# A change to a kernel

A Trainium2 kernel in raw Bass. Each change is traced through the code before it is run; then its result is given, and at the end why.

## The inputs

From the reference program:

~~~python
D_MODEL = 1024
BATCH = 1
SEQ = 256
DEPTH = 1
ATT_HEADS = 8
ATT_KV_HEADS = 2
ATT_HEAD_DIM = 64
ATT_GROUP = ATT_HEADS // ATT_KV_HEADS
WINDOW = 128
ATT_BLOCK = 128
RET_HEADS = 4
RET_KEY_DIM = 128
RET_VAL_DIM = 256
RET_CHUNK = 128
D_FF = -(-8 * D_MODEL // (3 * 256)) * 256
EPS = 1e-6
ATT_Q_W = ATT_HEADS * ATT_HEAD_DIM
ATT_KV_W = ATT_KV_HEADS * ATT_HEAD_DIM
RET_QK_W = RET_HEADS * RET_KEY_DIM
RET_V_W = RET_HEADS * RET_VAL_DIM
IN_WIDTHS = (ATT_Q_W, ATT_KV_W, ATT_KV_W, RET_QK_W, RET_QK_W, RET_V_W, RET_V_W, D_MODEL, D_MODEL)
D_IN = sum(IN_WIDTHS)
CHUNK = 64
MIX_A_WIDTH = D_MODEL // 2
MIX_B_WIDTH = D_MODEL - MIX_A_WIDTH
A_GROUPS = 8
A_GROUP_DIM = MIX_A_WIDTH // A_GROUPS
A_BLOCK = 128
B_HEADS = 8
B_HEAD_DIM = MIX_B_WIDTH // B_HEADS
B_LEFT_CHUNKS = 8
B_BAND = (B_LEFT_CHUNKS + 1) * CHUNK
REL_CLIP = 128
PEER_HEADS = 8
PEER_NKEYS = 128
PEER_EXPERTS = PEER_NKEYS * PEER_NKEYS
PEER_QDIM = 256
PEER_HALF = PEER_QDIM // 2
PEER_TOPK = 16
def setup_inputs(seed=0):
    out = dict(first_inputs(seed))
    for name, value in second_inputs(seed + 1).items():
        if name != "x":
            out[name + "_2"] = value
    return out
def setup_inputs(seed=0):
    import zlib
    import numpy as np
    out = dict(_drawn_inputs(seed))
    spreads = {}
    factors = {'norm_mix': 3.041,
     'att_sinks': 9.862,
     'ret_gn_gain': 6.869,
     'norm_ffn': 3.694,
     'ln_mix_g_2': 3.991,
     'gmlp_norm_g_2': 20.04,
     'q_norm_g_2': 8.0,
     'k_norm_g_2': 8.0,
     'rel_bias_2': 22.477,
     'ln_ffn_g_2': 64.0,
     'gmlp_b_s_2': 3.485}
    for name, (base, spread) in spreads.items():
        noise = np.random.default_rng([zlib.crc32(name.encode()), seed]).standard_normal(out[name].shape)
        drawn = base * np.exp(spread * noise) if base else spread * noise
        out[name] = __import__('jax').numpy.asarray(drawn.astype(out[name].dtype))
    for name, factor in factors.items():
        out[name] = (out[name] * factor).astype(out[name].dtype)
    return out
~~~

## The kernel

This version passes the check below. Parts that the changes do not touch are left out, as marked.

~~~python
import math
from contextlib import ExitStack
import concourse.bass as bass
from concourse import mybir
def two_block_kernel(
    nc, x, x_t, w_in, att_sinks, w_att_o, w_ret_o, w_out, norm_ffn, w_gate, w_up, w_down,
    final_norm, seam_cols, w_in_2, gmlp_norm_g_2, gmlp_ws_t, rel_bias_2,
    w_out_2, ln_ffn_g_2, peer_w_query_2, peer_keys_t, peer_uv, out,
):
    f32, f32r, u32 = mybir.dt.float32, mybir.dt.float32r, mybir.dt.uint32
    ALU, ACT, AX = mybir.AluOpType, mybir.ActivationFunctionType, mybir.AxisListType
    ds = bass.ds
    P = 128
    S, D = x.shape[1], x.shape[2]
    TB = S // P
    KD = D // P
# ... lines 17 to 24 left out
    NKEYS, TOPK, PEER_HEADS = 128, 16, 8
    HP = 2 * PEER_HEADS
    REL = rel_bias_2.shape[2]
    CHUNK = 512
# ... lines 29 to 38 left out
    def numbered(*groups):
        at, first = 0, {}
        for name, count in groups:
            first[name] = at
            at += count
# ... lines 44 to 66 stand in the diff
    PROBS_AT = {(b, h0 + h): 4 * n + h * (b + 1) for n, (b, h0, hn) in enumerate(SCORE_JOBS) for h in range(hn)}
    G_RET, G_BS, G_Q, G_K, G_MIX, G_COLS = 0, 8, 16, 17, 18, 32
    SC_MIX, SC_AQ, SC_FFN, SC_FINAL, SC_IN2, SC_PEER, SC_COLS = 0, 2, 4, 6, 8, 10, 12
    SCALES = numbered(("norm1", 1), ("norm2", 2), ("final", 1), ("norm4", 2))
# ... lines 71 to 76 left out
    with ctx:
        def sb(name, shape, dt=f32):
            return ctx.enter_context(nc.sbuf_tensor(name, shape, dt))
        def sem(name):
            return ctx.enter_context(nc.semaphore(name))
        RAW, BIG, ARENA = 4 * 2048, TB * IN1 + 512, 12288
        AT_RAW = 0
        AT_BIG = AT_RAW + RAW
        AT_ARENA = AT_BIG + BIG
# ... lines 86 to 90 left out
        AT_HT = AT_X + TB * D
        SLAB = AT_HT + 2 * KD * S
        slab_at = nc.sbuf_base + (-nc.sbuf_base) % 32
        ctx.enter_context(nc.sbuf_tensor("slab", [P, SLAB], f32))
        def at(name, offset, shape, dt=f32):
            return nc.alloc_sbuf_tensor_at(name, shape, dt, offset=slab_at + 4 * offset)
        x_sb = at("x_sb", AT_X, [P, TB, D])
        hT = [at("hT_hi", AT_HT, [P, KD, S], f32r), at("hT_lo", AT_HT + KD * S, [P, KD, S], f32r)]
        mix_whole, norm_whole = at("mix_whole", AT_HT, [P, KD, S]), at("norm_whole", AT_HT + KD * S, [P, KD, S])
# ... lines 100 to 108 left out
        query_raw = [[at(f"query{n}_{q}", query_at[n][q], [P, 2, CHUNK]) for q in range(4)] for n in range(4)]
# ... lines 110 to 125 left out
        ret_qk = at("ret_qk", AT_ARENA + 8704, [P, RH, 2, S])
        attT = [at("attT_hi", AT_ARENA + 10752, [P, 4, S], f32r), at("attT_lo", AT_ARENA, [P, 4, S], f32r)]
        ret_s = xn[:, 0, :].rearrange("p (h c i) -> p h c i", h=RH, c=TB)
        state = xn[:, 1, :].rearrange("p (h v) -> p h v", h=RH)
        ffT = [at("ffT_hi", AT_ARENA, [P, 22, S], f32r), at("ffT_lo", AT_ARENA + 22 * S, [P, 22, S], f32r)]
        ff_rows = xn[:, 0, :].rearrange("p (a b n) -> p a b n", a=2, b=TB)
# ... lines 132 to 138 stand in the diff
        ident = sb("ident", [P, P])
        scales = sb("scales", [P, SC_COLS])
        xT = xn[:].rearrange("p a b -> p (a b)").rearrange("p (k t) -> p k t", k=KD)
# ... lines 142 to 166 left out
        T = AT_BIG + 8192
        tk_work = at("tk_work", T, [P, 2 * P])
        tk_rest = at("tk_rest", T + 256, [P, 2 * P])
        cand = at("cand", T + 512, [P, TOPK * TOPK])
        cand_rest = at("cand_rest", T + 768, [P, TOPK * TOPK])
        hit = at("hit", T + 1024, [P, TOPK, TOPK])
# ... lines 173 to 179 stand in the diff
        pos = at("pos", T + 1408, [P, TOPK], u32)
        pos_ij = at("pos_ij", T + 1424, [P, 2, TOPK], u32)
        second = at("second", T + 1520, [P, 4])
        picked = at("picked", T + 1488, [P, 2, TOPK])
        ROW = AT_BIG + 11776
        best = [sb("best0", [P, TOPK]), at("best1", ROW, [P, TOPK])]
        g_exp, g_soft, hid, hid_g, wgt = [[at(f"{name}{i}", ROW + TOPK * (1 + 2 * n + i), [P, TOPK]) for i in range(2)]
                                          for n, name in enumerate(("g_exp", "g_soft", "hid", "hid_g", "wgt"))]
        neg_best, g_sum = [[at(f"{name}{i}", ROW + 256 + 16 * n + 8 * i, [P, 1]) for i in range(2)] for n, name in enumerate(("neg_best", "g_sum"))]
        g_inv = at("g_inv", ROW + 288, [P, 1])
        gemm = [ctx.enter_context(nc.psum_tensor(f"gemm{i}", [P, CHUNK], f32)) for i in range(4)]
        trb = [ctx.enter_context(nc.psum_tensor(f"trb{i}", [P, CHUNK], f32)) for i in range(2)]
        mmb = [ctx.enter_context(nc.psum_tensor(f"mmb{i}", [P, CHUNK], f32)) for i in range(2)]
# ... lines 193 to 200 left out
        xt_hi, xt_split, scale_ready, ws_masked = sem("xt_hi"), sem("xt_split"), sem("scale_ready"), sem("ws_masked")
# ... lines 202 to 204 left out
        query_landed = [[sem(f"query_landed{n}_{q}") for q in range(4)] for n in range(4)]
        left_filled, right_filled, query_filled = sem("left_filled"), sem("right_filled"), sem("query_filled")
        w_used = sem("w_used")
        g_filled = [sem("g_filled0"), sem("g_filled1")]
        g_free = [sem(f"g_free{i}") for i in range(4)]
        tr_hi = sem("tr_hi")
        tr_filled = sem("tr_filled")
        tr_out = [sem("tr_out0"), sem("tr_out1")]
        mm_filled = sem("mm_filled")
        mm_out = [sem("mm_out0"), sem("mm_out1")]
# ... lines 215 to 226 left out
        expert_ready, best_ready, gexp_done = sem("expert_ready"), sem("best_ready"), sem("gexp_done")
        row_free, row_dotted = sem("row_free"), sem("row_dotted")
        row_landed = [sem(f"row_landed{i}") for i in range(RING)]
        keys_landed = sem("keys_landed")
        v_landed, last_left_landed = [sem("v_landed0"), sem("v_landed1")], sem("last_left_landed")
# ... lines 232 to 234 left out
        dve_held, pool_held = sem("dve_held"), sem("pool_held")
        dve_step, pool_step = sem("dve_step"), sem("pool_step")
        class Steps:
            def __init__(self, engine, own):
                self.engine, self.own, self.n = engine, own, 0
            def put(self, ins):
                ins.then_inc(self.own, 1)
                self.n = self.n + 1
            def settle(self):
                self.engine.wait_ge(self.own, self.n)
# ... lines 245 to 255 left out
        def first_raw(k):
            return raw[:, 0, k // 4, (k % 4) * CHUNK:(k % 4 + 1) * CHUNK]
        block = ctx.enter_context(nc.Block())
# ... lines 259 to 265 stand in the diff
        IN2_COLS = [D, D + CHUNK, HALF, 2 * D, 0]
        @block.sync
        def _(sp):
            def load_x(b):
                sp.dma_start(x_sb[:, b, :], x[0, b * P:(b + 1) * P, :]).then_inc(x_landed[b], 16)
            def load_xt(piece, k, n):
                cols = slice(G_COLS + k * S if k else 0, G_COLS + (k + n) * S)
                sp.dma_start(gains_xT[:, cols], x_t[:, cols]).then_inc(xt_landed[piece], 16)
            def load_first(k):
                sp.dma_start(first_raw(k), w_in[0, k * P:(k + 1) * P, 0:CHUNK]).then_inc(first_landed[k], 16)
# ... lines 276 to 282 left out
            def half_free(c, half):
                if not (isinstance(c, int) and c < 2):
                    sp.wait_ge(lo_ready, (c - 2) * 4 + (2 * half + 2))
# ... lines 286 to 291 left out
            def load_ff(c, par, at):
                for half in range(2):
                    half_free(c, half)
                    dst = raw[:, par, half, :].rearrange("p (k n) -> p k n", k=KD // 2)
# ... lines 296 to 331 left out
            def load_query(n, q):
                sp.dma_start(query_raw[n][q][:], peer_w_query_2[0].rearrange("(k p) n -> p k n", p=P)[:, 2 * q:2 * q + 2, n * CHUNK:(n + 1) * CHUNK]
                             ).then_inc(query_landed[n][q], 16)
            sp.wait_ge(rel_stored, 16)
            for half in (1, 0):
                load_out(left_raw, half, 0, left_landed)
            sp.wait_ge(lo_ready, 4 * (C_U - 1) + 4)
            for half in (1, 0):
                load_out(right_raw, half, 1, right_landed)
            for q in range(4):
                sp.wait_ge(lo_ready, 4 * C_U + q + 1)
                load_query(0, q)
            sp.wait_ge(tr_filled, TR["qk_band"] + 4)
            for q in (0, 1):
                load_query(1, q)
            sp.wait_ge(tr_filled, TR["p_0"] + 2)
            load_query(1, 2)
            sp.wait_ge(mm_filled, MM["s_band"] + 6)
            for q in range(4):
                load_query(2, q)
            sp.wait_ge(mm_filled, MM["gate"] + 2)
            load_query(1, 3)
            for n in (4, 5):
                sp.wait_ge(mm_out[(MM["s_band"] + n) % 2], (MM["s_band"] + n) // 2 + 1)
# ... lines 356 to 361 stand in the diff
                    sp.wait_ge(out_ready, 2)
                else:
                    sp.wait_ge(left_out, 1)
                sp.dma_start(out[0, P:2 * P, n * CHUNK:(n + 1) * CHUNK], xn[:, 1, n * CHUNK:(n + 1) * CHUNK]).then_inc(stored, 16)
            sp.wait_ge(stored, 16 * 3)
        @block.gpsimd
        def _(pool):
# ... lines 369 to 448 left out
        def _(act):
# ... lines 450 to 461 left out
            def squares(b, half, spill=None):
                cols = slice(half * CHUNK, (half + 1) * CHUNK)
                nc.scalar.activation(junk[:, 4 + 2 * b + half, :] if spill is None else spill, x_sb[:, b, cols], ACT.Square, scale=D ** -0.5,
                                     accum_out=ss[:, 2 * b + half:2 * b + half + 1]).then_inc(squared, 1)
            def scale_of(at):
                return lambda b: scales[:, at + b:at + b + 1]
            def scaled(name, n):
                act.wait_ge(scale_ready, SCALES[name] + n)
            def residual_in(c, b):
                act.wait_ge(g_free[2 * (c % 2) + b], c // 2 + 1)
            def root_of(name, b):
                act.wait_ge(var_ready, RS[name] + b + 1)
                nc.scalar.activation(sd[:, b:b + 1], var[:, b:b + 1], ACT.Sqrt).then_inc(sd_ready, 1)
# ... lines 475 to 477 left out
            def tile_out(c, par, b, dst, func=ACT.Copy, scale=1.0, width=CHUNK):
                act.wait_ge(g_filled[b], c + 1)
                nc.scalar.activation(dst, gemm[2 * par + b][:, 0:width], func, scale=scale).then_inc(g_free[2 * par + b], 1)
            def pairs_out(c, par, dst, scale):
                for b in range(TB):
                    act.wait_ge(g_filled[b], c + 1)
                    nc.scalar.activation(dst(b).rearrange("p (i g d) -> p g i d", i=PAIRS, g=2),
                                         gemm[2 * par + b][:].rearrange("p (g i d) -> p g i d", g=2, i=PAIRS), ACT.Copy,
                                         scale=scale(b)).then_inc(g_free[2 * par + b], 1)
            def chunk_out(c, par, dst, func=ACT.Copy, scale=1.0, width=CHUNK):
                for b in range(TB):
                    tile_out(c, par, b, dst(b), func, scale(b), width)
            def softmax_exp(first, b, heads=range(HEADS)):
                act.wait_ge(max_ready, first + b + 1)
                for h in heads:
                    nc.scalar.activation(probs_of[b][:, h, :], probs_of[b][:, h, :], ACT.Exp, bias=neg_mx[:, b, h:h + 1],
                                         accum_out=den[:, b, h:h + 1]).then_inc(exp_done, 1)
# ... lines 495 to 503 stand in the diff
                    t = TR[name] + n
                    act.wait_ge(tr_filled, t + 1)
                    if gain is None:
                        nc.scalar.activation(dst[:, 4 * half:4 * half + 4, b * P:(b + 1) * P],
                                             trb[t % 2][:].rearrange("p (k t) -> p k t", k=4), ACT.Copy).then_inc(tr_hi, 1)
                    else:
                        for k in range(4):
                            ins = nc.scalar.activation(dst[:, 4 * half + k, b * P:(b + 1) * P], trb[t % 2][:, k * P:(k + 1) * P], ACT.Copy,
                                                       scale=gains[:, gain + 4 * half + k:gain + 4 * half + k + 1])
                        ins.then_inc(tr_hi, 1)
            def values_whole(b):
                m = MM[f"o_band_{b}"]
                act.wait_ge(g_filled[b], C_U + 1)
                act.wait_ge(mm_filled, m + 1)
                nc.scalar.activation(mix_whole[:, 4:8, b * P:(b + 1) * P], mmb[m % 2][:].rearrange("p (k t) -> p k t", k=4), ACT.Copy).then_inc(mm_out[m % 2], 1)
# ... lines 519 to 522 left out
            def right_piece_whole(piece):
                t = TR["norm4_10"] + piece
                act.wait_ge(tr_filled, t + 1)
                nc.scalar.activation(norm_whole[:, 4 + 2 * piece:6 + 2 * piece, 0:P], trb[t % 2][:, 0:2 * P].rearrange("p (k t) -> p k t", k=2),
                                     ACT.Copy).then_inc(tr_out[t % 2], 1)
            def late_squares(b, half):
                bank, count = RESIDUAL_BANK[b, half]
# ... lines 530 to 667 left out
            def squares_of(b, half, at, ready, count):
                act.wait_ge(ready, count)
                nc.scalar.activation(junk[:, at + 2 * b + half, :], x_sb[:, b, half * CHUNK:(half + 1) * CHUNK], ACT.Square,
                                     scale=D ** -0.5, accum_out=ss[:, at + 2 * b + half:at + 2 * b + half + 1]).then_inc(squared, 1)
# ... lines 672 to 741 left out
            right_piece_whole(0)
            late_squares(0, 1)
            right_piece_whole(1)
# ... lines 745 to 786 stand in the diff
                act.wait_ge(soft_ready, n + 1)
                for k in range(TOPK):
                    if k == TOPK - 2 and exp_next:
                        best_exp(n + 1, 1 - par)
                    act.wait_ge(row_dotted, n * TOPK + (k + 1))
                    nc.scalar.activation(hid_g[par][:, k:k + 1], hid[par][:, k:k + 1], ACT.Gelu_apprx_tanh,
                                         scale=1.0 if scaled_rows else query_scale(0)).then_inc(gelu_done, 1)
                    act.wait_ge(gelu_done, n * TOPK + (k + 1))
                    nc.scalar.activation(wgt[par][:, k:k + 1], hid_g[par][:, k:k + 1], ACT.Copy, scale=g_soft[par][:, k:k + 1]).then_inc(wgt_done, 1)
                    act.wait_ge(wgt_done, n * TOPK + (k + 1))
                    nc.scalar.activation(diag[k % RING][:], ident[:], ACT.Copy, scale=wgt[par][:, k:k + 1]).then_inc(diag_ready, 1)
# ... lines 798 to 805 stand in the diff
            def squared_half(half):
# ... lines 807 to 819 stand in the diff
            weigh(TB * PEER_HEADS - 1, 1, exp_next=False)
            act.wait_ge(half_added, 1)
            nc.scalar.activation(xn[:, 1, 0:CHUNK], gemm[1][:], ACT.Copy).then_inc(left_out, 1)
        @block.vector
        def _(dve):
# ... lines 825 to 834 left out
            def lo_columns(name, jobs=range(4), gain=None):
                for n in jobs:
# ... lines 837 to 839 left out
                    if gain is None:
                        V.tensor_tensor(hT[1][:, 4 * half:4 * half + 4, b * P:(b + 1) * P], trb[t % 2][:].rearrange("p (k t) -> p k t", k=4),
                                        hT[0][:, 4 * half:4 * half + 4, b * P:(b + 1) * P].bitcast(f32), ALU.subtract).then_inc(tr_out[t % 2], 1)
                    else:
                        for k in range(4):
                            g = gain + 4 * half + k
                            ins = V.scalar_tensor_tensor(out=hT[1][:, 4 * half + k, b * P:(b + 1) * P], in0=trb[t % 2][:, k * P:(k + 1) * P],
# ... lines 847 to 852 left out
            def inverse_root(at, width, job, dst=None, done=None):
# ... lines 854 to 862 left out
                ins = V.tensor_tensor(r if dst is None else dst, r, t, ALU.mult)
# ... lines 864 to 873 left out
            def gained(b, half, row):
                cols = slice(half * CHUNK, (half + 1) * CHUNK)
                V.tensor_tensor(xn[:, b, cols], x_sb[:, b, cols], row[:, cols], ALU.mult).then_inc(normed, 1)
            for q in range(4):
# ... lines 878 to 881 left out
                for k in (2 * q, 2 * q + 1):
                    dve.wait_ge(first_k_hi, k + 1)
                    ins = V.tensor_tensor(first_part_of(w_split[1], k), first_raw(k), first_part_of(w_split[0], k).bitcast(f32), ALU.subtract)
# ... lines 885 to 913 left out
            def alibi_scores(jobs):
                for n in jobs:
# ... lines 916 to 918 left out
                    for h in range(hn):
                        ins = V.scalar_tensor_tensor(out=probs_of[b][:, h0 + h, :], in0=neg_dist[:, 2 * P - w:2 * P], scalar=slopes[h0 + h],
# ... lines 921 to 1198 left out
            def gate_out(n):
                m = MM["gate"] + n
                dve.wait_ge(mm_filled, MM["gate"] + 2)
                for b in range(TB):
                    ins = V.tensor_tensor(proj2[:, b, HALF + 4 * n * HD:HALF + 4 * (n + 1) * HD].rearrange("p (g c) -> p g c", g=4),
# ... lines 1204 to 1214 left out
            def out2_row(b, half):
                bank, count = RESIDUAL_BANK[b, half]
# ... lines 1217 to 1222 left out
            def right_pieces():
                for piece, bank in enumerate((0, 3)):
                    dve.wait_ge(right_filled, piece + 1)
                    cols = slice(CHUNK + piece * HEAD_Q, CHUNK + (piece + 1) * HEAD_Q)
# ... lines 1227 to 1255 left out
            def selection(n, par, scores=(), in_place=False):
                halves = [slice(a * P, (a + 1) * P) for a in range(2)]
# ... lines 1258 to 1305 left out
            def experts_of(par, lo, hi, side=TOPK):
# ... lines 1307 to 1309 left out
                me.put(V.tensor_scalar(pos_ij[:, 0, r], pos[:, r], 4 if side == TOPK else 3, None, ALU.logical_shift_right))
                me.link(V.tensor_scalar(pos_ij[:, 1, r], pos[:, r], side - 1, None, ALU.bitwise_and))
                me.link(V.tensor_tensor(both, iota16[:, c].unsqueeze(1).unsqueeze(1).to_broadcast(shape), pos_ij[:, :, r].unsqueeze(3).to_broadcast(shape), ALU.is_equal))
                me.link(V.tensor_tensor(both, both, tk_ix[:, :, c].unsqueeze(2).to_broadcast(shape), ALU.mult))
# ... lines 1314 to 1332 stand in the diff
                return V.tensor_tensor(out.rearrange("p (i j) -> p i j", i=n), tk_top[:, 0, 0:n].unsqueeze(2).to_broadcast([P, n, n]),
                                       tk_top[:, 1, 0:n].unsqueeze(1).to_broadcast([P, n, n]), ALU.add)
            def first_eight():
                me.settle()
                V.scalar_tensor_tensor(out=expert[0][:, 0:1], in0=tk_ix[:, 0, 0:1], scalar=float(NKEYS), in1=tk_ix[:, 1, 0:1],
# ... lines 1338 to 1343 left out
                dve.sem_inc(dve_held, 1)
# ... lines 1345 to 1348 left out
                dve.sem_inc(dve_held, 1)
                V.scalar_tensor_tensor(out=expert[0][:, 1:2], in0=second[:, 3:4], scalar=second[:, 2:3], in1=second[:, 0:1],
                                       op0=ALU.mult, op1=ALU.add).then_inc(expert_ready, 1)
                me.link(V.max_index(pos[:, 0:EIGHT], best[0][:, 0:EIGHT], corner))
                experts_of(0, 2, EIGHT, side=EIGHT)
# ... lines 1354 to 1363 stand in the diff
                me.put(V.tensor_copy(cand[:].rearrange("p (i j) -> p i j", i=TOPK)[:, 0:EIGHT, 0:EIGHT], corner_rest.rearrange("p (i j) -> p i j", i=EIGHT)))
            def second_eight():
                me.settle()
# ... lines 1367 to 1373 stand in the diff
                for k in rows:
                    dve.wait_ge(row_landed[k % RING], n * 32 + 16 * (k // RING + 1))
                    u_row = uv_ring[k % RING][:, 0:D]
                    V.tensor_tensor_reduce(out=u_row, in0=u_row, in1=source, scale=1.0, scalar=0.0, op0=ALU.mult,
                                           op1=ALU.add, accum_out=hid[par][:, k:k + 1]).then_inc(row_dotted, 1)
            def soft(n, par):
                dve.wait_ge(gexp_done, n + 1)
                me.link(V.reciprocal(g_inv[:], g_sum[par][:]))
                V.tensor_scalar(g_soft[par][:], g_exp[par][:], g_inv[:], None, ALU.mult).then_inc(soft_ready, 1)
# ... lines 1383 to 1392 left out
            def first_tile_out():
                dve.wait_ge(row_free, RING + ROWS)
                for n in range(2):
                    cols = slice(n * CHUNK, (n + 1) * CHUNK)
                    ins = V.tensor_tensor(xn[:, 0, cols], gemm[2 * n][:], x_sb[:, 0, cols], ALU.add)
# ... lines 1398 to 1400 left out
            def last_tile_out():
                right = x_sb[:, 1, CHUNK:D]
                def weighed(k):
                    dve.wait_ge(wgt_done, (TB * PEER_HEADS - 1) * TOPK + k + 1)
                    dve.wait_ge(v_landed[k - APART], 16)
                    return dict(in0=uv_ring[k % RING][:, D + CHUNK:2 * D], scalar=wgt[1][:, k:k + 1], in1=right, op0=ALU.mult, op1=ALU.add)
                me.link(V.scalar_tensor_tensor(out=right, **weighed(APART)))
                dve.wait_ge(row_free, RING + 2 * ROWS - 2)
                me.link(V.tensor_tensor(right, gemm[3][:], right, ALU.add))
# ... lines 1410 to 1416 stand in the diff
            whole_grid()
            gated(1)
            second_eight()
# ... lines 1420 to 1430 left out
            dve.wait_ge(scale_ready, SCALES["norm4"] + 2)
# ... lines 1432 to 1451 left out
        def _(pe):
# ... lines 1453 to 1456 left out
            def mm_bank(n):
                if n >= 2:
                    pe.wait_ge(mm_out[n % 2], n // 2)
                return mmb[n % 2]
            def tr_ready(n):
                pe.wait_ge(tr_out[n % 2], n // 2 + 1)
            def mm_ready(n):
                pe.wait_ge(mm_out[n % 2], n // 2 + 1)
            def turn(n, sources, rows=P):
                bank = tr_bank(n)
                for i, src in enumerate(sources):
                    last = nc.tensor.transpose(bank[0:rows, i * P:i * P + src.shape[0]], src, ident[0:src.shape[0], 0:src.shape[0]])
                last.then_inc(tr_filled, 1)
            def three(bank, act_k, w, b, first, last):
                cols = slice(b * P, (b + 1) * P)
# ... lines 1472 to 1726 left out
            def gate():
# ... lines 1728 to 1751 left out
            def whole_product(bank, columns, w, q, b, first, final):
                for j in range(2):
                    last = nc.tensor.matmul(bank, columns[:, 2 * q + j, b * P:(b + 1) * P], w[:, j, :], start=(q == first and j == 0), stop=(q == final and j == 1))
                return last
# ... lines 1756 to 1760 left out
            def out_part(half, q, b):
                bank, count = RESIDUAL_BANK[b, half]
                if q % 2 == 0:
                    pe.wait_ge((left_landed, right_landed)[half][q // 2], 16)
                if q == 2:
                    pe.wait_ge(g_free[bank], count - 1)
# ... lines 1767 to 1772 left out
            def right_piece(piece, quarters):
                cols = slice(piece * HEAD_Q, (piece + 1) * HEAD_Q)
                for q in quarters:
                    if piece == 0 and q % 2 == 0:
                        pe.wait_ge(right_landed[q // 2], 16)
                    if q == 2:
                        pe.wait_ge(g_free[3 * piece], FREED + 1 - piece)
                    mixed_ready(q, 0)
                    last = whole_product(gemm[3 * piece][:, 0:HEAD_Q], mix_whole, right_raw[:, q, :, cols], q, 0, 2, 1)
                if q == 1:
                    last.then_inc(right_filled, 1)
# ... lines 1784 to 1832 stand in the diff
            u_part(0, 0)
            turn_band_probs((0, 1))
# ... lines 1835 to 1847 left out
            right_piece(1, (2, 3, 0, 1))
            right_piece_columns(0)
            first_part(0)
# ... lines 1851 to 1870 stand in the diff
                for k in range(first, first + rows):
                    pe.wait_ge(diag_ready, i * rows + (b * ROWS + (k + 1 if rows == TOPK else at + k - first + 1)))
                    last_head = end and b == TB - 1
                    if last_head and k >= APART:
                        pe.wait_ge(last_left_landed if k == TOPK - 1 else v_landed[0], 16)
                    for n in range(1 if last_head and k >= APART else 2):
                        last_row = (APART - 1 if n else TOPK - 1) if last_head else TOPK - 1
                        last = nc.tensor.matmul(gemm[b + 2 * n][:], diag[k % RING][:], uv_ring[k % RING][:, D + n * CHUNK:D + (n + 1) * CHUNK],
                                                start=(begin and k == 0 and (b == 0 or n == 1)), stop=(end and k == last_row))
                    last.then_inc(half_added if last_head and k == TOPK - 1 else row_free, 1)
                    if k in after:
                        after[k]()
            def part(n, q, b):
                return lambda: query_part(n, q, b)
            def right(q):
# ... lines 1886 to 1909 stand in the diff
                add_rows(1, i, rows=RING, at=RING)
            add_rows(1, 0, end=True, first=RING, rows=RING, at=ROWS - RING)
NAMES = ["x", "x_t", "w_in", "att_sinks", "w_att_o", "w_ret_o", "w_out", "norm_ffn", "w_gate", "w_up", "w_down",
# ... lines 1913 to 1938 left out
~~~

## The check

Each version is built for the chip and then run in the instruction-level simulator with its race detector on. The run must end, and the outputs must be finite and agree with the reference within bounds. A version can fail by a data race, a semaphore race, a deadlock, NaN or inf, wrong values, a read of memory that it has not written, or a refusal by the build. The simulator fills memory that was never written with NaN and refuses most reads of bytes that still belong to an earlier tile.

## Change 1, to the kernel above

~~~diff
--- before.py
+++ after.py
@@ -44,23 +44,23 @@
         return first
     TR = numbered(("q_att", 2), ("k_att", 1), ("ret_qk", 4), ("p_att", 6),
                   ("ret", 4), ("merged", 4), ("norm2", 4), ("ff", 11), ("norm3", 4),
-                  ("qk_band", 4), ("p_0", 2), ("mixed_00", 1), ("norm4_00", 1), ("norm4_10", 2), ("first_q", 1),
-                  ("p_1a", 2), ("p_1b", 2), ("second_q", 1), ("mixed_01", 1), ("q_1_0", 1), ("norm4_01", 1), ("norm4_11", 1),
-                  ("q_2_0", 1), ("q_3_0", 1), ("q_1_1", 1), ("q_0_1", 1), ("q_2_1", 1), ("q_3_1", 1))
+                  ("qk_band", 4), ("p_0", 2), ("mixed_00", 1), ("norm4_00", 1), ("norm4_10", 2),
+                  ("p_1a", 2), ("p_1b", 2), ("mixed_01", 1), ("norm4_01", 1), ("norm4_11", 1))
     P_BAND = [TR["p_0"], TR["p_0"] + 1, TR["p_1a"], TR["p_1a"] + 1, TR["p_1b"], TR["p_1b"] + 1]
     SPLIT = numbered(("att", 2), ("ret", 4), ("merged", 4), ("norm2", 4), ("ff", 11), ("norm3", 4))
     MM = numbered(("s_att", 6), ("ret_s", 4), ("o_att", 2), ("ret_state", 2), ("ret_o", 4),
-                  ("s_band", 6), ("o_band_0", 1), ("gate", 2), ("first_s", 1), ("o_band_1", 1), ("second_s", 1),
+                  ("s_band", 6), ("o_band_0", 1), ("gate", 2), ("first_s", 2), ("o_band_1", 1), ("second_s", 1),
                   ("s_1_0", 1), ("s_2_0", 1), ("s_3_0", 1), ("s_1_1", 1), ("s_0_1", 1), ("s_2_1", 1), ("s_3_1", 1))
     RS = numbered(("norm1", 1), ("ret", 1), ("norm2", 2), ("final", 2), ("band", 1), ("gate", 1), ("norm4", 2))
     NORM = numbered(("norm2", 1), ("norm3", 1), ("norm4", 1))
     HEAD_Q = CHUNK // 2
+    BLOCKS = CHUNK // P
     C_U = C_IN2 + 4
     FREED = (C_IN2 + 3) // 2 + 1
     RESIDUAL_BANK = {(0, 0): (2, FREED + 1), (0, 1): (3, FREED + 1), (1, 0): (3, FREED + 2), (1, 1): (3, FREED + 3)}
-    QUERY_BANK = {(1, 0): (1, FREED + 1), (2, 0): (1, FREED + 2), (3, 0): (3, FREED + 3), (1, 1): (1, FREED + 3), (0, 1): (3, FREED + 4),
-                  (2, 1): (1, FREED + 4), (3, 1): (3, FREED + 5)}
-    QUERY_FILLED = {job: n + 3 for n, job in enumerate(QUERY_BANK)}
+    QUERY_BANK = {(1, 0): (1, FREED + 2), (2, 0): (1, FREED + 3), (3, 0): (3, FREED + 3), (1, 1): (1, FREED + 4), (0, 1): (3, FREED + 4),
+                  (2, 1): (1, FREED + 5), (3, 1): (3, FREED + 5)}
+    QUERY_FILLED = {job: n + 4 for n, job in enumerate(QUERY_BANK)}
     SCORE_JOBS = [(0, 0, 4), (0, 4, 4), (1, 0, 2), (1, 4, 2), (1, 2, 2), (1, 6, 2)]
     PAIRS = HEADS // 2
     FIRST_HEADS, LAST_HEADS = (0, 1, 4, 5), (2, 3, 6, 7)
@@ -132,7 +132,6 @@
         ff_silu = xn[:, 1, :].rearrange("p (a b n) -> p a b n", a=2, b=TB)
         kT2 = at("kT2", AT_ARENA + 8192, [P, PAIRS, S])
         sq = at("sq", AT_ARENA + 10240, [P, 2, TB, HALF])
-        qp = at("qp", AT_ARENA + 5120, [P, TB, CHUNK])
         qpT = at("qpT", AT_BIG, [P, 4, S])
         keys_t = at("keys_t", AT_ARENA + 10240, [P, HP, P])
         peer_sc = at("peer_sc", AT_BIG + 1536, [P, TB * PEER_HEADS, 2 * P])
@@ -173,7 +172,7 @@
         hits = at("hits", T + 768, [P, 2, TOPK, TOPK])
         expert = [at(f"expert{i}", T + 1280 + TOPK * i, [P, TOPK], u32) for i in range(2)]
         diag = [at(f"diag{i}", (T + 1536 if i < 4 else AT_EXTRA) + P * (i % 4), [P, P]) for i in range(RING)]
-        first_row = at("first_row", T + 1536, [P, 2 * P])
+        second_t = at("second_t", T + 1536, [P, 2, P])
         first_t = at("first_t", T + 1792, [P, 2, P])
         tk_top = at("tk_top", T + 1312, [P, 2, TOPK])
         tk_ix = at("tk_ix", T + 1344, [P, 2, TOPK], u32)
@@ -259,7 +258,6 @@
         def landed(c):
             ffn_so_far = len([k for k in range(C_FF, C_DOWN) if k % 2 == c % 2 and k <= c])
             return 16 * (c // 2 + 1) + 16 * ffn_so_far
-        FIRST_COLS, SECOND_COLS = slice(0, HEAD_Q), slice(HEAD_Q, CHUNK)
         def job_of(name, n):
             return (n % 2, n // 2) if name in NORM else (n // 2, n % 2)
         SQUARES = numbered(("norm1", 4), ("norm2", 4), ("final", 8), ("gate", 2), ("norm4", 4))
@@ -356,6 +354,9 @@
             for q in range(4):
                 load_query(3, q)
             sp.wait_ge(out_ready, 1)
+            for k in range(2):
+                sp.wait_ge(v_landed[k], 16)
+            sp.wait_ge(last_left_landed, 16)
             sp.dma_start(out[0, 0:P, :], xn[:, 0, :]).then_inc(stored, 16)
             for n in (1, 0):
                 if n == 1:
@@ -495,9 +496,9 @@
             def tr_out_copy(n, dst, rows=P, scale=1.0, tiles=4):
                 act.wait_ge(tr_filled, n + 1)
                 nc.scalar.activation(dst, trb[n % 2][0:rows, :].rearrange("p (k t) -> p k t", k=tiles), ACT.Copy, scale=scale).then_inc(tr_out[n % 2], 1)
-            def mm_out_copy(n, dst):
+            def mm_out_copy(n, dst, scale=1.0):
                 act.wait_ge(mm_filled, n + 1)
-                nc.scalar.activation(dst, mmb[n % 2][:], ACT.Copy).then_inc(mm_out[n % 2], 1)
+                nc.scalar.activation(dst, mmb[n % 2][:], ACT.Copy, scale=scale).then_inc(mm_out[n % 2], 1)
             def hi_columns(name, jobs=range(4), dst=hT[0], gain=None):
                 for n in jobs:
                     half, b = job_of(name, n)
@@ -745,42 +746,37 @@
             root_of("norm4", 0)
             def query_scale(b):
                 return scales[:, SC_PEER + b:SC_PEER + b + 1]
-            def half_query_out(filled, cols):
-                act.wait_ge(query_filled, filled)
-                nc.scalar.activation(first_row[:], gemm[2][:, cols], ACT.Copy, scale=query_scale(0)).then_inc(g_free[2], 1)
-            def half_query_columns(name):
-                t = TR[name]
-                act.wait_ge(tr_filled, t + 1)
-                nc.scalar.activation(first_t[:], trb[t % 2][:, 0:2 * P].rearrange("p (k t) -> p k t", k=2), ACT.Copy).then_inc(tr_out[t % 2], 1)
+            def first_block_out():
+                act.wait_ge(query_filled, 1)
+                nc.scalar.activation(first_t[:, 0, :], gemm[2][:, 0:P], ACT.Copy).then_inc(g_free[2], 1)
+            def second_blocks_out():
+                act.wait_ge(query_filled, 3)
+                nc.scalar.activation(second_t[:], gemm[1][:, 0:2 * P].rearrange("p (k t) -> p k t", k=2), ACT.Copy).then_inc(g_free[1], 1)
             def second_scores():
                 m = MM["second_s"]
                 act.wait_ge(mm_filled, m + 1)
-                nc.scalar.activation(tk_work[:], mmb[m % 2][:, 0:2 * P], ACT.Copy).then_inc(mm_out[m % 2], 1)
-            def queries_out(n, b):
-                scaled("norm4", b + 1)
+                nc.scalar.activation(tk_work[:], mmb[m % 2][:, 0:2 * P], ACT.Copy, scale=query_scale(0)).then_inc(mm_out[m % 2], 1)
+            def query_columns(n, b):
                 act.wait_ge(query_filled, QUERY_FILLED[n, b])
                 bank = QUERY_BANK[n, b][0]
-                nc.scalar.activation(qp[:, b, :], gemm[bank][:], ACT.Copy, scale=query_scale(b)).then_inc(g_free[bank], 1)
-            def query_columns(n, b):
-                tr_out_copy(TR[f"q_{n}_{b}"], qpT[:, :, b * P:(b + 1) * P])
+                nc.scalar.activation(qpT[:, :, b * P:(b + 1) * P], gemm[bank][:].rearrange("p (k t) -> p k t", k=BLOCKS), ACT.Copy).then_inc(g_free[bank], 1)
             def scores_out(n, b):
                 at = PEER_HEADS * b + 2 * n
-                mm_out_copy(MM[f"s_{n}_{b}"], peer_sc[:, at:at + 2, :].rearrange("p n k -> p (n k)"))
-            def best_exp(n, par):
+                scaled("norm4", b + 1)
+                mm_out_copy(MM[f"s_{n}_{b}"], peer_sc[:, at:at + 2, :].rearrange("p n k -> p (n k)"), scale=query_scale(b))
+            def best_exp(n, par, scale=1.0):
                 act.wait_ge(best_ready, n + 1)
-                nc.scalar.activation(g_exp[par][:], best[par][:], ACT.Exp, bias=neg_best[par][:], accum_out=g_sum[par][:]).then_inc(gexp_done, 1)
-            scaled("norm4", 1)
-            half_query_out(1, FIRST_COLS)
-            half_query_columns("first_q")
+                nc.scalar.activation(g_exp[par][:], best[par][:], ACT.Exp, bias=neg_best[par][:], scale=scale, accum_out=g_sum[par][:]).then_inc(gexp_done, 1)
+            first_block_out()
             nc.scalar.preload_act_table(ACT.Gelu_apprx_tanh)
             gmlp_u(1)
             probs_columns((2, 3, 4, 5))
-            half_query_out(2, SECOND_COLS)
+            second_blocks_out()
             values_whole(1)
-            half_query_columns("second_q")
             mixed_whole(1)
             nc.scalar.preload_act_table(ACT.Exp)
-            best_exp(0, 0)
+            scaled("norm4", 1)
+            best_exp(0, 0, query_scale(0))
             nc.scalar.preload_act_table(ACT.Gelu_apprx_tanh)
             second_scores()
             def weigh(n, par, scaled_rows=True, exp_next=True, after={}):
@@ -798,8 +794,6 @@
                     if k in after:
                         after[k]()
             def taken(n, b):
-                return lambda: queries_out(n, b)
-            def turned(n, b):
                 return lambda: query_columns(n, b)
             def scored(n, b):
                 return lambda: scores_out(n, b)
@@ -807,13 +801,13 @@
                 return lambda: late_squares(1, half)
             def whole(half):
                 return lambda: normed_whole(half, 1)
-            weigh(0, 0, scaled_rows=False, after={7: squared_half(0), 13: taken(1, 0), 15: turned(1, 0)})
-            weigh(1, 1, scaled_rows=False, after={2: scored(1, 0), 3: whole(0), 12: squared_half(1), 15: whole(1)})
-            weigh(2, 0, scaled_rows=False, after={7: taken(2, 0), 9: turned(2, 0), 12: scored(2, 0), 13: lambda: root_of("norm4", 1)})
-            weigh(3, 1, after={6: taken(3, 0), 8: turned(3, 0), 11: scored(3, 0)})
-            weigh(4, 0, after={3: taken(1, 1), 6: turned(1, 1), 8: scored(1, 1), 15: taken(0, 1)})
-            weigh(5, 1, after={2: turned(0, 1), 4: scored(0, 1), 11: taken(2, 1), 14: turned(2, 1)})
-            weigh(6, 0, after={0: scored(2, 1), 7: taken(3, 1), 10: turned(3, 1), 12: scored(3, 1)})
+            weigh(0, 0, scaled_rows=False, after={7: squared_half(0), 13: taken(1, 0)})
+            weigh(1, 1, scaled_rows=False, after={0: scored(1, 0), 3: whole(0), 12: squared_half(1), 15: whole(1)})
+            weigh(2, 0, scaled_rows=False, after={7: taken(2, 0), 10: scored(2, 0), 13: lambda: root_of("norm4", 1)})
+            weigh(3, 1, after={6: taken(3, 0), 9: scored(3, 0)})
+            weigh(4, 0, after={3: taken(1, 1), 6: scored(1, 1), 15: taken(0, 1)})
+            weigh(5, 1, after={2: scored(0, 1), 11: taken(2, 1), 14: scored(2, 1)})
+            weigh(6, 0, after={7: taken(3, 1), 10: scored(3, 1)})
             with act.Fori(3, PEER_HEADS - 1) as i:
                 weigh(i * 2 + 1, 1)
                 weigh(i * 2 + 2, 0)
@@ -1314,19 +1308,24 @@
                 me.link(V.tensor_reduce(picked[:, :, r], both, axis=AX.X, op=ALU.add))
                 V.scalar_tensor_tensor(out=expert[par][:, r], in0=picked[:, 0, r], scalar=float(NKEYS), in1=picked[:, 1, r],
                                        op0=ALU.mult, op1=ALU.add).then_inc(expert_ready, 1)
-            first_scores = mmb[MM["first_s"] % 2][:, 0:2 * P]
+            first_scores = [mmb[(MM["first_s"] + a) % 2][:, 0:P] for a in range(2)]
+            def second_feature_block():
+                dve.wait_ge(query_filled, 2)
+                V.tensor_copy(first_t[:, 1, :], gemm[0][:, 0:P]).then_inc(g_free[0], 1)
             def both_halves(eight):
-                values = tk_rest[:] if eight else first_scores
-                halves = [slice(a * P, (a + 1) * P) for a in range(2)]
+                values = [tk_rest[:, a * P:(a + 1) * P] for a in range(2)] if eight else first_scores
                 cols = slice(8 * eight, 8 * eight + 8)
                 me.settle()
                 dve.sem_inc(dve_held, 1)
                 for a in range(2):
-                    me.put(V.max(tk_top[:, a, cols], values[:, halves[a]]))
+                    if not eight:
+                        dve.wait_ge(mm_filled, MM["first_s"] + a + 1)
+                        dve.sem_inc(dve_held, 1)
+                    me.put(V.max(tk_top[:, a, cols], values[a]))
                 for a in range(2):
                     dve.wait_ge(dve_step, me.n - 1)
                     dve.sem_inc(dve_held, 1)
-                    me.put(V.max_index(tk_ix[:, a, cols], tk_top[:, a, cols], values[:, halves[a]]))
+                    me.put(V.max_index(tk_ix[:, a, cols], tk_top[:, a, cols], values[a]))
             EIGHT = TOPK // 2
             corner, corner_rest = cand_rest[:, 0:EIGHT * EIGHT], cand_rest[:, EIGHT * EIGHT:2 * EIGHT * EIGHT]
             def sums(out, n):
@@ -1354,10 +1353,13 @@
             def without_first_eight():
                 dve.sem_inc(dve_held, 1)
                 me.put(V.match_replace(corner_rest, best[0][:, 0:EIGHT], corner, -3.0e38))
-                me.put(V.match_replace(tk_rest[:, 0:P], tk_top[:, 0, 0:EIGHT], first_scores[:, 0:P], -3.0e38))
-                me.settle()
-                V.match_replace(tk_rest[:, P:2 * P], tk_top[:, 1, 0:EIGHT], first_scores[:, P:2 * P], -3.0e38).then_inc(mm_out[MM["first_s"] % 2], 1)
-                dve.wait_ge(mm_out[MM["first_s"] % 2], MM["first_s"] // 2 + 1)
+                for a in range(2):
+                    if a == 1:
+                        me.settle()
+                    V.match_replace(tk_rest[:, a * P:(a + 1) * P], tk_top[:, a, 0:EIGHT], first_scores[a], -3.0e38).then_inc(mm_out[(MM["first_s"] + a) % 2], 1)
+                for a in range(2):
+                    n = MM["first_s"] + a
+                    dve.wait_ge(mm_out[n % 2], n // 2 + 1)
             def whole_grid():
                 both_halves(1)
                 me.link(sums(cand[:], TOPK))
@@ -1367,7 +1369,7 @@
                 dve.sem_inc(dve_held, 1)
                 me.put(V.max(best[0][:, EIGHT:TOPK], cand[:]))
                 me.settle()
-                V.tensor_scalar(neg_best[0][:], best[0][:, 0:1], -1.0, None, ALU.mult).then_inc(best_ready, 1)
+                V.tensor_scalar(neg_best[0][:], best[0][:, 0:1], scales[:, SC_PEER:SC_PEER + 1], -1.0, ALU.mult, ALU.mult).then_inc(best_ready, 1)
                 dve.sem_inc(dve_held, 1)
                 me.link(V.max_index(pos[:, EIGHT:TOPK], best[0][:, EIGHT:TOPK], cand[:]))
             def dots(n, par, source, rows):
@@ -1410,7 +1412,8 @@
                 V.scalar_tensor_tensor(out=xn[:, 1, CHUNK:D], **weighed(APART + 1)).then_inc(out_ready, 1)
             def scored(m):
                 return [(m % 2, m // 2 + 1)]
-            dve.wait_ge(mm_filled, MM["first_s"] + 1)
+            second_feature_block()
+            dve.wait_ge(scale_ready, SCALES["norm4"] + 1)
             both_halves(0)
             first_eight()
             without_first_eight()
@@ -1784,49 +1787,60 @@
             def right_piece_columns(piece):
                 pe.wait_ge(normed, 4 * (NORM["norm4"] - 1) + 2 + piece)
                 turn(TR["norm4_10"] + piece, [xn[:, 0, CHUNK + piece * HEAD_Q + i * P:CHUNK + piece * HEAD_Q + (i + 1) * P] for i in range(2)])
+            def query_block(bank, n, i, b, ks, at):
+                for k in ks:
+                    last = nc.tensor.matmul(bank[:, at * P:(at + 1) * P], query_raw[n][k // 2][:, k % 2, i * P:(i + 1) * P], norm_whole[:, k, b * P:(b + 1) * P],
+                                            start=(k == 0), stop=(k == KD - 1))
+                return last
             def first_part(q):
                 pe.wait_ge(query_landed[0][q], 16)
                 if q == 0:
                     pe.wait_ge(g_free[2], FREED + 1)
-                if q == 0:
+                    pe.wait_ge(g_free[0], FREED + 2)
                     tr_ready(TR["norm4_00"])
                 if q >= 2:
                     tr_ready(TR["norm4_10"] + q - 2)
-                last = whole_product(gemm[2][:, FIRST_COLS], norm_whole, query_raw[0][q][:, :, FIRST_COLS], q, 0, 0, 3)
-                if q == 3:
+                for i in range(2):
+                    last = query_block(gemm[2 - 2 * i], 0, i, 0, (2 * q, 2 * q + 1), 0)
+                    if q == 3:
+                        last.then_inc(query_filled, 1)
+            def first_score(i):
+                if i == 0:
+                    pe.wait_ge(g_free[2], FREED + 2)
+                else:
+                    pe.wait_ge(g_free[0], FREED + 3)
+                bank = mm_bank(MM["first_s"] + i)
+                nc.tensor.matmul(bank[:, 0:P], first_t[:, i, :], keys_t[:, i, :], start=True, stop=True).then_inc(mm_filled, 1)
+            def second_block(i):
+                if i == 0:
+                    pe.wait_ge(g_free[1], FREED + 1)
+                last = query_block(gemm[1], 0, 2 + i, 0, range(KD), i)
+                if i == 1:
                     last.then_inc(query_filled, 1)
-            def second_part(q):
-                last = whole_product(gemm[2][:, SECOND_COLS], norm_whole, query_raw[0][q][:, :, SECOND_COLS], q, 0, 0, 3)
-                if q == 3:
+            def second_score():
+                pe.wait_ge(g_free[1], FREED + 2)
+                bank = mm_bank(MM["second_s"])
+                for i in range(2):
+                    last = nc.tensor.matmul(bank[:, i * P:(i + 1) * P], second_t[:, i, :], keys_t[:, 2 + i, :], start=True, stop=True)
+                last.then_inc(mm_filled, 1)
+            def query_part(n, i, b):
+                bank, count = QUERY_BANK[n, b]
+                if i == 0:
+                    if b == 0:
+                        for q in range(4):
+                            pe.wait_ge(query_landed[n][q], 16)
+                    if (n, b) == (1, 1):
+                        for half in range(2):
+                            tr_ready(TR[f"norm4_{half}1"])
+                    pe.wait_ge(g_free[bank], count)
+                last = query_block(gemm[bank], n, i, b, range(KD), i)
+                if i == BLOCKS - 1:
                     last.then_inc(query_filled, 1)
-            def query_part(n, q, b):
-                bank, count = QUERY_BANK[n, b]
-                if b == 0:
-                    pe.wait_ge(query_landed[n][q], 16)
-                if (n, b) == (1, 1) and q % 2 == 0:
-                    tr_ready(TR[f"norm4_{q // 2}1"])
-                if q == 0:
-                    pe.wait_ge(g_free[bank], count)
-                last = whole_product(gemm[bank][:], norm_whole, query_raw[n][q], q, b, 0, 3)
-                if q == 3:
-                    last.then_inc(query_filled, 1)
-            def turn_half_query(name, freed):
-                pe.wait_ge(g_free[2], freed)
-                turn(TR[name], [first_row[:, i * P:(i + 1) * P] for i in range(2)])
-            def score_half_query(name, score, first_key):
-                tr_ready(TR[name])
-                bank = mm_bank(MM[score])
-                for i in range(2):
-                    last = nc.tensor.matmul(bank[:, i * P:(i + 1) * P], first_t[:, i, :], keys_t[:, first_key + i, :], start=True, stop=True)
-                last.then_inc(mm_filled, 1)
-            def turn_query(n, b):
-                bank, count = QUERY_BANK[n, b]
-                pe.wait_ge(g_free[bank], count + 1)
-                turn(TR[f"q_{n}_{b}"], [qp[:, b, i * P:(i + 1) * P] for i in range(4)])
             def score_query(n, b):
-                tr_ready(TR[f"q_{n}_{b}"])
+                bank_taken, count = QUERY_BANK[n, b]
+                pe.wait_ge(g_free[bank_taken], count + 1)
                 bank = mm_bank(MM[f"s_{n}_{b}"])
-                for i in range(4):
+                for i in range(BLOCKS):
                     last = nc.tensor.matmul(bank[:, i * P:(i + 1) * P], qpT[:, i, b * P:(b + 1) * P], keys_t[:, 4 * n + i, :], start=True, stop=True)
                 last.then_inc(mm_filled, 1)
             score_band((4, 5))
@@ -1851,20 +1865,19 @@
             right_piece_columns(1)
             for q in range(1, 4):
                 first_part(q)
+            pe.wait_ge(keys_landed, 16)
             u_part(0, 1, (0,))
-            turn_half_query("first_q", FREED + 2)
+            first_score(0)
+            first_score(1)
             u_part(0, 1, (1,))
-            pe.wait_ge(keys_landed, 16)
-            score_half_query("first_q", "first_s", 0)
             for q in range(1, 4):
                 u_part(q, 1)
             turn_band_probs((2, 3, 4, 5))
-            for q in range(4):
-                second_part(q)
+            second_block(0)
+            second_block(1)
             band_values(1)
-            turn_half_query("second_q", FREED + 3)
             mixed_columns(1)
-            score_half_query("second_q", "second_s", 2)
+            second_score()
             for q in (2, 3, 0, 1):
                 out_part(0, q, 1)
             def add_rows(b, i, begin=False, end=False, after={}, first=0, rows=TOPK, at=0):
@@ -1886,24 +1899,21 @@
                 return lambda: out_part(1, q, 1)
             def columns_of(half):
                 return lambda: norm4_columns(half, 1)
-            def turned(n, b):
-                return lambda: turn_query(n, b)
             def scored(n, b):
                 return lambda: score_query(n, b)
-            pe.wait_ge(g_free[0], FREED + 2)
-            pe.wait_ge(g_free[2], FREED + 3)
-            add_rows(0, 0, begin=True, after={4: part(1, 0, 0), 6: part(1, 1, 0), 9: part(1, 2, 0), 11: part(1, 3, 0), 14: turned(1, 0)})
-            add_rows(0, 1, after={0: scored(1, 0), 1: columns_of(0), 2: right(2), 4: right(3), 6: right(0), 8: right(1), 13: columns_of(1), 15: part(2, 0, 0)})
-            add_rows(0, 2, after={1: part(2, 1, 0), 3: part(2, 2, 0), 5: part(2, 3, 0), 8: turned(2, 0), 10: scored(2, 0), 13: part(3, 0, 0), 15: part(3, 1, 0)})
-            add_rows(0, 3, after={1: part(3, 2, 0), 4: part(3, 3, 0), 7: turned(3, 0), 9: scored(3, 0), 11: part(1, 0, 1), 13: part(1, 1, 1), 15: part(1, 2, 1)})
-            add_rows(0, 4, after={1: part(1, 3, 1), 4: turned(1, 1), 6: scored(1, 1), 7: part(0, 0, 1), 9: part(0, 1, 1), 11: part(0, 2, 1), 13: part(0, 3, 1)})
-            add_rows(0, 5, after={0: turned(0, 1), 2: scored(0, 1), 3: part(2, 0, 1), 5: part(2, 1, 1), 7: part(2, 2, 1), 9: part(2, 3, 1),
-                                  12: turned(2, 1), 14: scored(2, 1), 15: part(3, 0, 1)})
-            add_rows(0, 6, after={1: part(3, 1, 1), 3: part(3, 2, 1), 5: part(3, 3, 1), 8: turned(3, 1), 10: scored(3, 1)})
+            pe.wait_ge(g_free[0], FREED + 3)
+            pe.wait_ge(g_free[2], FREED + 2)
+            add_rows(0, 0, begin=True, after={4: part(1, 0, 0), 6: part(1, 1, 0), 9: part(1, 2, 0), 11: part(1, 3, 0), 14: scored(1, 0)})
+            add_rows(0, 1, after={1: columns_of(0), 2: right(2), 4: right(3), 6: right(0), 8: right(1), 13: columns_of(1), 15: part(2, 0, 0)})
+            add_rows(0, 2, after={1: part(2, 1, 0), 3: part(2, 2, 0), 5: part(2, 3, 0), 8: scored(2, 0), 13: part(3, 0, 0), 15: part(3, 1, 0)})
+            add_rows(0, 3, after={1: part(3, 2, 0), 4: part(3, 3, 0), 7: scored(3, 0), 11: part(1, 0, 1), 13: part(1, 1, 1), 15: part(1, 2, 1)})
+            add_rows(0, 4, after={1: part(1, 3, 1), 4: scored(1, 1), 7: part(0, 0, 1), 9: part(0, 1, 1), 11: part(0, 2, 1), 13: part(0, 3, 1)})
+            add_rows(0, 5, after={0: scored(0, 1), 3: part(2, 0, 1), 5: part(2, 1, 1), 7: part(2, 2, 1), 9: part(2, 3, 1), 12: scored(2, 1), 15: part(3, 0, 1)})
+            add_rows(0, 6, after={1: part(3, 1, 1), 3: part(3, 2, 1), 5: part(3, 3, 1), 8: scored(3, 1)})
             add_rows(0, 0, rows=RING, at=7 * TOPK)
             add_rows(0, 0, end=True, first=RING, rows=RING, at=(PEER_HEADS - 1) * TOPK + RING)
             for bank in (1, 3):
-                pe.wait_ge(g_free[bank], FREED + 5 + bank // 3)
+                pe.wait_ge(g_free[bank], FREED + 6)
             nc.tensor.matmul(gemm[1][:], ident[:], x_sb[:, 1, 0:CHUNK], start=True, stop=False)
             add_rows(1, 0, begin=True, rows=RING)
             with pe.Fori(0, 2 * PEER_HEADS - 2) as i:
~~~

### Trace

1. The diff in order.
 - Tables: TR drops every query transpose; `first_s` takes two MM slots; bank 1 counts in QUERY_BANK rise by one; QUERY_FILLED is `n + 4`.
 - SBUF: `qp` removed; `first_row` becomes `second_t` at T+1536.
 - SP: waits on `v_landed[0..1]` and `last_left_landed` before the first output store.
 - ACT: query blocks are copied unscaled from gemm, already transposed; the scale moves to the score copies and to `best_exp`.
 - DVE: `second_feature_block` is added; `first_scores` spans two mmb banks; `neg_best` takes the scale.
 - PE: `query_block` makes the weights stationary; the turns are removed; the `after` schedules and g_free waits are rewritten.

2. Product shape. `matmul(bank[:, at*P:(at+1)*P], query_raw[n][k // 2][:, k % 2, i*P:(i+1)*P], norm_whole[:, k, b*P:(b+1)*P])` computes lhsT.T @ rhs, as the Trainium skill's TensorE page defines it. The result has 128 query features on partitions and 128 tokens in columns, which is what the old transpose delivered. `score_query` then takes `qpT[:, i, b*P..]` as lhsT and gives tokens × keys. Values match, except for the scale.

3. Accumulation flags. In `first_part`, does alternating two open groups lose sums? i=0 goes to gemm[2] and i=1 to gemm[0], so the groups sit in different banks. start is at k=0 (q=0) and stop at k=7 (q=3). In `second_block` two and in `query_part` four column groups share one bank, each finishing all eight k before the next start. The PSUM page says a start clears bits, not data, so finished columns remain. The `add_rows` matmuls between parts go to gemm[0] and gemm[2], while the parts use 1 and 3.

4. Scale. `scores_out` and `second_scores` copy with `scale=query_scale`. Head 0 stays unscaled: Exp receives `scale*best + bias`, with bias `best[0]*scale*-1`. An RMS scale is positive, so the order of the top 16 holds. ACT waits `scaled("norm4", 1)` before `best_exp`, and DVE waits `SCALES["norm4"] + 1` before using the column. Could that DVE wait hang? The old first scores already needed this scale through ACT's `half_query_out`, and DVE waited for those scores at this same point, so the producer stands earlier. Closed.

5. query_filled: `first_part(3)` gives 1 then 2, and `second_block(1)` gives 3. ACT waits for 1 and 3, DVE for 2. Jobs get 4 to 10, in QUERY_BANK order. PE order is (1,0),(2,0),(3,0),(1,1),(0,1),(2,1),(3,1), which agrees.

6. g_free, with F = FREED.
 - Bank 2: waits F+1, released to F+2 by `first_block_out`; `add_rows` waits F+2.
 - Bank 0: F+2 is the count the old `add_rows` waited for after right piece 0; `second_feature_block` raises it to F+3, which is the new wait.
 - Bank 1: `second_block` F+1, released to F+2; (1,0) F+2, (2,0) F+3, (1,1) F+4, (2,1) F+5, ending F+6.
 - Bank 3: F+3, F+4, F+5, ending F+6. The final loop waits F+6 on both.

7. MM numbering. `s_band` starts at 18, `o_band_0` is 24, gate 25–26, `first_s` 27–28, `o_band_1` 29, `second_s` 30, `s_1_0` 31. `mm_bank(27)` needs mm_out[1] ≥ 13 (25 freed), and 28 needs mm_out[0] ≥ 14 (26 freed). Is 26 freed in time? `gate_out` covers four groups of both token blocks per n, so the first block's norm4 columns, turned earlier, appear to need both; its call sites are left out.

8. New dependency: `mm_bank(29)` now needs 27 freed, which happens in `without_first_eight`. Does DVE need `o_band_1` before that? The printed sequence is `second_feature_block`, `both_halves(0)`, `first_eight`, `without_first_eight`, `whole_grid`, `gated(1)`. Its waits before the release are query_filled 2 and mm_filled 28 and 29, reached by PE before `band_values(1)`, and scale_ready, whose producer stands earlier. No cycle appears; a few lines inside `first_eight` are left out.

9. Could the closing mm_out waits be met by other increments? mm_out[1] ≥ 14 comes from 27; the next increment, 29, follows a PE instruction that itself waited for 14. mm_out[0] ≥ 15 likewise precedes 30. The waits are unambiguous.

10. DVE `both_halves(0)`: per half, `wait_ge(mm_filled, MM["first_s"] + a + 1)`, then `max`. While PE writes mmb[0] for a=1, DVE may read mmb[1]: separate banks. `max_index` waits `me.n - 1`, hence a=0's max, then both maxes. In `without_first_eight` the a=0 replace no longer signals dve_step, but the loop on mm_out waits for both replaces before tk_rest is read.

11. TR numbering: `norm4_10` 48–49, p_1a 50–51, p_1b 52–53, `mixed_01` 54, `norm4_01` 55, `norm4_11` 56. PE turns in that order; each bank's previous user is two earlier. 56 waits for 54, freed by `mixed_whole(1)` before the weigh loops. Nothing waits on a removed turn in the printed lines.

12. Overlays. `second_t` lies under diag0–1 and `first_t` under diag2–3. ACT's first diag write follows `second_scores`, whose wait on mm_filled 31 shows PE has read both buffers. `first_t[:, 1]` is now a DVE write, guarded for PE by g_free[0] ≥ F+3. Former occupants of these bytes are left out.

13. qpT reuse. ACT's `taken(2,0)` in weigh 2 overwrites (1,0)'s columns; `scored(1,0)` in weigh 1 waited for PE's score. The remaining pairs alternate: 6/9, 3/6, 15/2, 11/14, 7/10. PE's matching jobs come no later: parts end row 2 k=5 against ACT k=7, score k=8 against ACT k=10; row 6 ends 5 against 7, then 8 against 10. ACT runs `after[k]` once diag k is issued, so neither blocks the other.

14. Query inputs. `query_part` at i=0 waits for all four landed quarters when b=0, and both norm4_x1 columns for (1,1); (0,1) follows in PE order. `keys_landed` is waited for before `first_score`. Its load condition is left out; the wait moves ahead of two early u parts only, plus the removed turn.

15. SP's added waits are for last-head loads that PE and DVE already require. No printed line makes those loads depend on this store, and the second-tile stores come after.

16. Operands: DVE copying PSUM to SBUF in fp32 is legal, as is a [P,1] scalar with an immediate. The riskiest new access is PE's `o_band_1` write into mmb[1], where DVE was reading head 0's scores; `mm_bank` with `wait_ge(mm_out[n % 2], n // 2)` closes it, at 14. No fault follows from the printed lines, so the expectation is that the version passes, with left-out load conditions as the remaining doubt.

Verdict before the run: it passes the check (chance of passing: 81 in 100).

### Result

The version passed the check. It also gave the right result on a Trainium2 chip.

## Why change 1 passed

A near version read memory that it had not written, or went out of bounds:

~~~text
RuntimeError: Attempt to read data for sbuf tensor probs_t_94 (id: 53) accessed memory that's potentially conflicting with
  - second_t_104 (line 96, 
~~~

From that version to this one:

~~~diff
--- before.py
+++ after.py
@@ -133,5 +133,4 @@
         kT2 = at("kT2", AT_ARENA + 8192, [P, PAIRS, S])
         sq = at("sq", AT_ARENA + 10240, [P, 2, TB, HALF])
-        second_t = at("second_t", AT_ARENA + 5120, [P, 2, P])
         qpT = at("qpT", AT_BIG, [P, 4, S])
         keys_t = at("keys_t", AT_ARENA + 10240, [P, HP, P])
@@ -174,4 +173,5 @@
         expert = [at(f"expert{i}", T + 1280 + TOPK * i, [P, TOPK], u32) for i in range(2)]
         diag = [at(f"diag{i}", (T + 1536 if i < 4 else AT_EXTRA) + P * (i % 4), [P, P]) for i in range(RING)]
+        second_t = at("second_t", T + 1536, [P, 2, P])
         first_t = at("first_t", T + 1792, [P, 2, P])
         tk_top = at("tk_top", T + 1312, [P, 2, TOPK])
~~~

The easiest place to break is the address of `second_t`. ACT runs `probs_columns((2, 3, 4, 5))`, then `second_blocks_out()`, then `values_whole(1)`. The write to `second_t` waits only for `query_filled` 3, which PE raises in `second_block(1)`, before `band_values(1)`. So `second_t` is filled while the band probabilities are still to be read.

The near version put it at `AT_ARENA + 5120`, the place of the removed `qp`. Its message names a read of `probs_t` whose bytes conflict with `second_t`; the reader is likely the matmul in `band_values(1)`. `qp` was safe there because its first write, `taken(1, 0)` after k=13 of `weigh(0, ...)`, came behind `values_whole(1)`, which waits for that product.

This version uses `at("second_t", T + 1536, [P, 2, P])`, the bytes of the removed `first_row`: the same 256 columns, already written by `half_query_out(2, SECOND_COLS)` at this point of ACT's order. The later users, `diag[0]` and `diag[1]`, are written only after `second_scores()`, whose wait shows that PE has finished with `second_t`.

The deciding rule, that bytes still to be read as one tensor may not be rewritten as another, comes from the message and the stated check.

The trace in hindsight. Step 12 came nearest: it settles `second_t` against the later `diag` writes. For the time before, it stops at "Former occupants of these bytes are left out", though the diff prints `first_row` at T+1536 and its copy at the same point of ACT's order. The near version's fault lay there; step 16's riskiest access, `mmb[1]`, was sound but was not it. Step 7 on product 26, step 8 inside `first_eight` and step 14 on `keys_landed` rested on left-out lines; the pass settles those doubts for the checked build and the correct chip run agrees.

To carry over. When a removed buffer's bytes are given to a new one, compare the first writes: if the new one comes earlier, check that every read of the previous occupant is already behind it.
